# A change to a kernel

A Trainium2 kernel in Tile for eight cores. Each change is traced through the code before it is run; then its result is given, and at the end why.

## The inputs

From the reference program:

~~~python
D_MODEL = 1024
BATCH = 1
SEQ = 512
DEPTH = 2
N_A = DEPTH // 2
N_B = DEPTH - N_A
HG_HEADS = 8
HG_EXPAND = 128
HG_FDIM = HG_HEADS * HG_EXPAND
HG_HEAD_V = D_MODEL // HG_HEADS
HG_CHUNK = 64
DA_HEADS = 8
DA_HEAD_DIM = D_MODEL // (2 * DA_HEADS)
DA_V_DIM = 2 * DA_HEAD_DIM
DA_QDIM = DA_HEADS * 2 * DA_HEAD_DIM
DA_VDIM_TOTAL = DA_HEADS * DA_V_DIM
Q_BLOCK = 128
REL_BUCKETS = 32
REL_MAX_DIST = 128
D_FF = 2816
CONV_W = 3
EPS = 1e-6
kernel_name = 'yoco_hgrn2_diffattn_convffn'
_drawn_inputs = setup_float32
def setup_float32(seed: int = 0) -> dict:
    key = jax.random.key(0)
    ks = jax.random.split(key, 22)
    def nrm(k, shape, scale):
        return jax.random.normal(k, shape, jnp.float32) * scale
    def gain(k, shape):
        return 1.0 + nrm(k, shape, 0.02)
    D = D_MODEL
    return {
        'x': nrm(ks[0], (BATCH, SEQ, D), 1.0),
        'a_w_in': nrm(ks[1], (N_A, D, 3 * HG_FDIM + HG_HEADS * HG_HEAD_V), D ** -0.5),
        'a_w_out': nrm(ks[2], (N_A, HG_HEADS * HG_HEAD_V, D), (HG_HEADS * HG_HEAD_V) ** -0.5),
        'a_gnorm': gain(ks[3], (N_A, HG_HEADS * HG_HEAD_V)),
        'a_lb_logits': nrm(ks[4], (N_A + 1, HG_FDIM), 0.5),
        'b_w_q': nrm(ks[5], (N_B, D, DA_QDIM), D ** -0.5),
        'b_w_o': nrm(ks[6], (N_B, DA_VDIM_TOTAL, D), DA_VDIM_TOTAL ** -0.5),
        'b_lam_q1': nrm(ks[7], (N_B, DA_HEAD_DIM), 0.1),
        'b_lam_k1': nrm(ks[8], (N_B, DA_HEAD_DIM), 0.1),
        'b_lam_q2': nrm(ks[9], (N_B, DA_HEAD_DIM), 0.1),
        'b_lam_k2': nrm(ks[10], (N_B, DA_HEAD_DIM), 0.1),
        'b_subln': gain(ks[11], (N_B, DA_V_DIM)),
        'kv_norm': gain(ks[12], (D,)),
        'kv_w': nrm(ks[13], (D, DA_QDIM + DA_VDIM_TOTAL), D ** -0.5),
        'rel_table': nrm(ks[14], (REL_BUCKETS, DA_HEADS), 0.5),
        'norm_mix': gain(ks[15], (DEPTH, D)),
        'norm_ffn': gain(ks[16], (DEPTH, D)),
        'ffn_w_up': nrm(ks[17], (DEPTH, D, 2 * D_FF), D ** -0.5),
        'ffn_conv_w': nrm(ks[18], (DEPTH, CONV_W, 2 * D_FF), CONV_W ** -0.5),
        'ffn_conv_b': nrm(ks[19], (DEPTH, 2 * D_FF), 0.02),
        'ffn_w_down': nrm(ks[20], (DEPTH, D_FF, D), D_FF ** -0.5),
        'final_norm': gain(ks[21], (D,)),
    }
def setup_float32(seed=0):
    import zlib
    import numpy as np
    out = dict(_drawn_inputs(seed))
    spreads = {}
    factors = {'a_gnorm': 4.178,
     'b_lam_k1': 24.272,
     'b_lam_q2': 21.912,
     'b_lam_k2': 33.955,
     'b_subln': 24.53,
     'kv_norm': 4.083,
     'norm_ffn': 2.907,
     'final_norm': 7.537,
     'b_lam_q1': 8.0,
     'ffn_conv_b': 2.777}
    for name, (base, spread) in spreads.items():
        noise = np.random.default_rng([zlib.crc32(name.encode()), seed]).standard_normal(out[name].shape)
        drawn = base * np.exp(spread * noise) if base else spread * noise
        out[name] = __import__('jax').numpy.asarray(drawn.astype(out[name].dtype))
    for name, factor in factors.items():
        out[name] = (out[name] * factor).astype(out[name].dtype)
    return out
def setup_inputs():
    return {k: jnp.asarray(v).astype(jnp.bfloat16) for k, v in setup_float32(0).items()}
~~~

## The kernel

This version passes the check below.

~~~python
import math
import numpy as np
import ml_dtypes
from concourse import mybir
import concourse.bass as bass
BF = mybir.dt.bfloat16
F32 = mybir.dt.float32
HF = mybir.dt.float16
U8 = mybir.dt.uint8
ALU = mybir.AluOpType
AF = mybir.ActivationFunctionType
AX = mybir.AxisListType
EPS = 1e-6
GROUPS = [list(range(8))]
LAMBDA_INIT = 0.8 - 0.6 * math.exp(-0.3 * 1)
NEG = -1e30
MS = (128, 128, 96)
R8 = ("core_a", "core_b", "hbm")
def input_shard_spec():
    return {
        "a_gnorm": (None, R8),
        "a_lb_logits": (None, R8),
        "norm_ffn": (None, R8),
        "a_w_out": (None, None, R8),
        "b_w_q": (None, None, R8),
        "b_w_o": (None, None, R8),
        "ffn_w_down": (None, R8, None),
        "rel_table": (None, R8),
    }
def _bucket(n):
    n = max(n, 0)
    if n < 16:
        return n
    v = np.log(np.float32(max(n, 1)) / np.float32(16)) / np.float32(math.log(128 / 16))
    return min(16 + int(np.float32(v) * np.float32(16)), 31)
def _consts():
    eye = np.eye(128, dtype=np.float32)
    anti = eye[::-1].copy()
    s = np.arange(128)
    mask = ((s[:, None] <= s[None, :]) & (s[:, None] // 64 == s[None, :] // 64)).astype(np.uint8)
    onehot = np.zeros((33, 640), np.float32)
    for m in range(640):
        rel = 511 - m
        onehot[_bucket(rel) if rel >= 0 else 32, m] = 1.0
    fold = np.zeros((128, 256), np.float32)
    for p in range(128):
        fold[p, 7 + 8 * (p % 16)] = 1.0
    place = np.zeros((128, 1920), np.float32)
    place[:, 896:1024] = eye
    m4 = (s[:, None] // 4 == s[None, :] // 4).astype(np.float32)
    b = lambda a: a.astype(ml_dtypes.bfloat16)
    return dict(eye=b(eye), anti=b(anti), mask=mask, onehot=b(onehot), fold=b(fold), place=b(place), m4=m4)
def kernel(tc, ins, outs):
    nc = tc.nc
    V, A, P, T, SP = nc.vector, nc.scalar, nc.gpsimd, nc.tensor, nc.sync
    C = {k: nc.inline_tensor(v, name="kc_" + k) for k, v in _consts().items()}
    rk = nc.sync.partition_id()
    rkp = nc.gpsimd.partition_id()
    ds = bass.ds
    out_flat = outs[0][0].flatten()
    with (
        tc.sbuf_pool(name="w", bufs=1) as wp,
        tc.sbuf_pool(name="a", bufs=1) as ap_,
        tc.sbuf_pool(name="t", bufs=2) as tp,
        tc.tile_pool(name="dr", bufs=1, space=bass.MemoryType.DRAM) as dr,
        tc.tile_pool(name="psm", bufs=4, space=bass.MemoryType.PSUM) as psm,
        tc.tile_pool(name="pss", bufs=4, space=bass.MemoryType.PSUM) as pss,
    ):
        def mm():
            return psm.tile([128, 512], F32, name="mm", tag="mm")
        def sm():
            return pss.tile([128, 512], F32, name="sm", tag="sm")
        def smb():
            return pss.tile([128, 1024], BF, name="smb", tag="sm")
        xsb = wp.tile([128, 4, 1024], BF, name="xsb", tag="e0")
        xv = ins["x"][0].rearrange("(n p) d -> p n d", p=128)
        ident = wp.tile([128, 128], BF, name="ident")
        stg = wp.tile([24, 128], BF, name="stg")
        stb = wp.tile([6, 128], BF, name="stb")
        stc = wp.tile([16, 352], BF, name="stc")
        win = wp.tile([128, 4, 8, 128], BF, name="win", tag="e2")
        wiv = ins["a_w_in"][0].rearrange("(k p) (s f) -> p s k f", p=128, s=4)
        anti = wp.tile([128, 128], BF, name="anti")
        onehot = wp.tile([33, 640], BF, name="onehot")
        tab = wp.tile([33, 1], BF, name="tab")
        V.memset(tab[:], NEG)
        mask = wp.tile([128, 128], U8, name="mask")
        ones = wp.tile([128, 128], BF, name="ones")
        onesf = wp.tile([128, 256], F32, name="onesf")
        negh = wp.tile([128, 4], F32, name="negh")
        xc = wp.tile([128, 4, 128], BF, name="xc")
        cw = ins["ffn_conv_w"][:, :, :].rearrange("l t (g c) -> (l t g) c", g=2)
        cb = ins["ffn_conv_b"][:, :].rearrange("l (g c) -> (l g) c", g=2)
        lamv = wp.tile([128, 4, 64], BF, name="lamv")
        kvw = ins["kv_w"][:, :].rearrange("d (s c) -> s d c", s=2)
        def wtile(name, tag=None):
            return wp.tile([128, 8, 128], BF, name=name, tag=tag or name)
        def colw(t, src):
            SP.dma_start(out=t[:], in_=src.rearrange("(k p) c -> p k c", p=128))
        wout, wk, wq, wv, wo = wtile("wout", "e3"), wtile("wk"), wtile("wq"), wtile("wv"), wtile("wo")
        wup = [wp.tile([128, 2, 8, 352], BF, name=f"wup{l}") for l in range(2)]
        wdn = [wp.tile([128, 3, 1024], BF, name="wdn0"), None]
        def load_up(l):
            uv = ins["ffn_w_up"][l].rearrange("(k p) (g c) -> p g k c", p=128, g=2)
            for g in range(2):
                SP.dma_start(out=wup[l][:, g], in_=uv[:, g, :, ds(rk * 352, 352)])
        def load_dn(l):
            for j, m in enumerate(MS):
                SP.dma_start(out=wdn[l][0:m, j], in_=ins["ffn_w_down"][l][j * 128 : j * 128 + m, :])
        def load_in(s_):
            SP.dma_start(out=win[:, s_], in_=wiv[:, s_, :, ds(rk * 128, 128)])
        A.dma_start(out=stg[0:16, :], in_=ins["norm_mix"][:, :].rearrange("l (k p) -> (l k) p", p=128))
        A.dma_start(out=stg[16:24, :], in_=ins["kv_norm"][:].rearrange("(k p) -> k p", p=128))
        A.dma_start(out=stb[1:3, :], in_=ins["a_lb_logits"][:, :])
        A.dma_start(out=stb[0:1, :], in_=ins["a_gnorm"][:, :])
        P.dma_start(out=stc[0:12, :], in_=cw[:, ds(rkp * 352, 352)])
        P.dma_start(out=stc[12:16, :], in_=cb[:, ds(rkp * 352, 352)])
        P.dma_start(out=stb[3:4, :], in_=ins["b_subln"][:, :])
        P.dma_start(out=stb[4:6, :], in_=ins["norm_ffn"][:, :])
        identh = wp.tile([128, 128], HF, name="identh")
        P.memset(negh[:], -0.5)
        P.memset(ones[:], 1.0)
        P.memset(onesf[:], 1.0)
        SP.dma_start(out=ident[:], in_=C["eye"][:, :])
        with tc.manual_schedule(engines={mybir.EngineType.SP}):
            for n in range(2):
                SP.dma_start(out=xsb[:, n, :], in_=xv[:, n, :])
            load_in(1)
            for n in range(2, 4):
                SP.dma_start(out=xsb[:, n, :], in_=xv[:, n, :])
            load_in(0)
            load_in(2)
            SP.dma_start(out=mask[:], in_=C["mask"][:, :])
            load_in(3)
            SP.dma_start(out=xc[:], in_=xv[:, :, ds(rk * 128, 128)])
            colw(wout, ins["a_w_out"][0])
            load_up(0)
            load_dn(0)
            SP.dma_start(out=onehot[:], in_=C["onehot"][:, :])
            SP.dma_start(out=tab[0:32, :], in_=ins["rel_table"][:, :])
            SP.dma_start(out=anti[:], in_=C["anti"][:, :])
            for i, nm in enumerate(("b_lam_q1", "b_lam_k1", "b_lam_q2", "b_lam_k2")):
                SP.dma_start(out=lamv[:, i, :], in_=ins[nm][0:1, :].to_broadcast([128, 64]))
            colw(wk, kvw[0][:, ds(rk * 128, 128)])
            colw(wq, ins["b_w_q"][0])
            colw(wv, kvw[1][:, ds(rk * 128, 128)])
        fold = wp.tile([128, 256], BF, name="fold")
        m4 = wp.tile([128, 128], F32, name="m4")
        fgain = wp.tile([128, 256], BF, name="fgain")
        fg_src = ins["final_norm"][:].rearrange("(g c) -> g c", g=4)
        fg4 = wp.tile([4, 256], BF, name="fg4")
        sel4 = wp.tile([4, 128], BF, name="sel4")
        csel = nc.inline_tensor(
            (np.arange(4)[:, None] == (np.arange(128)[None, :] % 4)).astype(ml_dtypes.bfloat16), name="kc_sel4"
        )
        H2 = range(2)
        big = [[ap_.tile([128, 8, 256], HF, name=f"rx_{i}{h}") for h in H2] for i in range(5)]
        r_o, r_x1, r_y0, r_x2, r_o2 = big
        r_x3, r_f = r_x1, r_y0
        r_y1 = [t[:].rearrange("p (n g) c -> p n (g c)", n=2) for t in r_o]
        s_o, s_x1, s_x2, s_x3 = [[ap_.tile([128, 8, 2], F32, name=f"sx_{i}{h}") for h in H2] for i in range(4)]
        shared = [t for lst in (*big, s_o, s_x1, s_x2, s_x3) for t in lst]
        with tc.collective(replica_groups=GROUPS, shared_outs=[t[:] for t in shared], sems=24) as cc:
            free_sems = list(cc.sems)
            def xchg(dst, src, **pat):
                s = free_sems.pop(0)
                inc = cc.remote_dma_broadcast_einops(dst, src, remote_sem=s, **pat)
                cc.wait_inc(s, inc, acquire=[dst])
            def gather(dst, src):
                xchg(dst[:], src, repeat="R p f -> S p R f")
            def power(ss, n, dt=F32):
                r = tp.tile([128, n], dt, name=f"rs_r{n}", tag=f"rs_r{n}{dt}", bufs=4)
                P.tensor_tensor(r[:], ss, negh[:, 0:n], op=ALU.pow)
                return r
            def mean(ss, dim, n):
                t = tp.tile([128, n], F32, name=f"rs_t{n}", tag=f"rs_t{n}", bufs=3)
                V.tensor_scalar(t[:], ss, 1.0 / dim, EPS, op0=ALU.mult, op1=ALU.add)
                return t
            def bcast(r, n, name):
                ps = sm()
                for i in range(n):
                    T.matmul(ps[:, i * 128 : (i + 1) * 128], lhsT=r[:, i : i + 1].to_broadcast([128, 128]), rhs=ident[:], start=True, stop=True)
                rb = tp.tile([128, n * 128], F32, name=name, tag="rb", bufs=3)
                A.copy(rb[:], ps[:, 0 : n * 128])
                return rb
            def norm_a(recv, both=False):
                t = tp.tile([128, 2], F32, name="tot", tag="tot", bufs=3)
                V.reduce_sum(t[:], recv[:].rearrange("p r n -> p n r"), axis=AX.X)
                r = power(t[:], 2, HF)
                return r, (power(t[:], 2) if both else None)
            def send_ssq(dst, sq):
                ps = sm()
                for i in range(2):
                    T.matmul(ps[:, i : i + 1], lhsT=sq[:, i * 128 : (i + 1) * 128], rhs=ones[:, 0:1], start=True, stop=True)
                t = tp.tile([128, 2], F32, name="ssend", tag="ssend", bufs=4)
                V.tensor_scalar(t[:], ps[:, 0:2], 1.0 / 1024.0, EPS / 8.0, op0=ALU.mult, op1=ALU.add)
                gather(dst, t[:])
            vec = wp.tile([128, 128], F32, name="vec")
            col = lambda i: vec[:, i : i + 1]
            g0 = vec[:, 0:8]
            gn, subln = col(24), col(27)
            gf = [col(28), col(29)]
            vc = wp.tile([128, 3, 16], F32, name="vc")
            V.memset(vc[:], 0.0)
            convw = lambda l, j, t, g: vc[:, j, l * 6 + t * 2 + g : l * 6 + t * 2 + g + 1]
            convb = lambda l, j, g: vc[:, j, 12 + l * 2 + g : 13 + l * 2 + g]
            hT = wp.tile([128, 8, 512], HF, name="hT", tag="e1")
            ss0 = [tp.tile([128, 2], F32, name=f"ss0{h}", bufs=1) for h in H2]
            rst0, rb0 = [], []
            diag = {}
            ld = tp.tile([128, 1], F32, name="ld", bufs=1)
            lt = tp.tile([128, 1], F32, name="lt", bufs=1)
            la = wp.tile([128, 2], F32, name="la")
            lan = wp.tile([128, 1], F32, name="lan")
            scm = []
            for n in range(4):
                s_ = ap_.tile([128, 128], BF, name=f"scm{n}")
                P.memset(s_[:], 0.0)
                scm.append(s_)
            uu = {}
            for j in range(3):
                u = ap_.tile([128, 2, 514], HF, name=f"u{j}")
                P.memset(u[:, :, 0:2], 0.0)
                uu[0, j] = uu[1, j] = u
            qz = [[ap_.tile([128, 256], HF, name=f"qz{h}{c}") for c in range(2)] for h in H2]
            for h in H2:
                for c in range(2):
                    P.memset(qz[h][c][64 * (1 - c) : 64 * (1 - c) + 64, :], 0.0)
            for l in range(2):
                diag[l] = wp.tile([128, 18, 128], BF, name=f"diag{l}")
            def make_diag(l, j, eng):
                for g in range(2):
                    for t in range(3):
                        i = j * 6 + g * 3 + t
                        if eng == "P":
                            P.tensor_scalar(diag[l][:, i, :], ident[:], convw(l, j, t, g), None, op0=ALU.mult)
                        else:
                            A.activation(diag[l][:, i, :], ident[:], AF.Copy, scale=convw(l, j, t, g))
            def proj(seg, h):
                ps = mm()
                for k in range(8):
                    T.matmul(ps[:, 0:256], lhsT=win[:, seg, k, :], rhs=hT[:, k, h * 256 : (h + 1) * 256], start=(k == 0), stop=(k == 7))
                return ps
            pts = {}
            def x_t(n):
                pts[n] = smb()
                ptv = pts[n][:].rearrange("p (k t) -> p k t", k=8)
                for k in range(8):
                    T.transpose(ptv[:, k, :], xsb[:, n, k * 128 : (k + 1) * 128], ident[:])
            def x_e(n):
                ptv = pts[n][:].rearrange("p (k t) -> p k t", k=8)
                o_ = hT[:, :, n * 128 : (n + 1) * 128]
                V.tensor_tensor(o_[:, 0:5], ptv[:, 0:5], g0[:, 0:5].unsqueeze(2).to_broadcast([128, 5, 128]), op=ALU.mult)
                for k in range(5, 8):
                    A.activation(o_[:, k], ptv[:, k], AF.Copy, scale=g0[:, k : k + 1])
            def x_s(n):
                sc = ss0[n // 2][:, n % 2 : n % 2 + 1]
                jk = tp.tile([128, 1024], BF, name="junk", tag="junk")
                if n % 2:
                    V.scalar_tensor_tensor(jk[:], xsb[:, n], 1.0, xsb[:, n], op0=ALU.mult, op1=ALU.mult, accum_out=sc)
                else:
                    A.activation(jk[:], xsb[:, n], AF.Square, accum_out=sc)
            r0h = []
            def x_norm(h):
                t = mean(ss0[h][:], 1024.0, 2)
                r16 = power(t[:], 2, HF)
                rst0.append(power(t[:], 2))
                r0h.append(r16)
            th, kk, qs, eq, ek, vv, zq, zg, sgl = [], [], [], [], [], [], [], [], []
            bcum = ap_.tile([128, 512], F32, name="bcum")
            bv_ = bcum[:].rearrange("p (c t) -> p c t", t=64)
            gd = tp.tile([128, 8], F32, name="gd", bufs=1)
            G = wp.tile([128, 8], F32, name="G")
            dmid = []
            def gate_f(h):
                ps = proj(1, h)
                rb0.append(bcast(r0h[h], 2, f"rb0{h}"))
                z = tp.tile([128, 256], F32, name="zf", tag="z", bufs=4)
                V.tensor_tensor(z[:], ps[:, 0:256], rb0[h][:], op=ALU.mult)
                t = ap_.tile([128, 256], F32, name=f"th{h}")
                A.activation(t[:], z[:], AF.Tanh, scale=0.5)
                th.append(t)
            def gate_k(h):
                k_ = ap_.tile([128, 256], HF, name=f"kk{h}")
                V.tensor_scalar(k_[:], th[h][:], lan[:], la[:, 0:1], op0=ALU.mult, op1=ALU.add)
                kk.append(k_)
            def in_z(seg, h, lst):
                ps = proj(seg, h)
                z = ap_.tile([128, 256], F32, name=f"z{seg}{h}", tag=f"z{seg}{h}")
                V.tensor_tensor(z[:], ps[:, 0:256], rb0[h][:], op=ALU.mult)
                lst.append(z)
            def in_v(h):
                ps = mm()
                for n in range(2):
                    for k in range(8):
                        t0 = h * 256 + n * 128
                        T.matmul(ps[:, n * 128 : (n + 1) * 128], lhsT=hT[:, k, t0 : t0 + 128], rhs=win[:, 2, k, :], start=(k == 0), stop=(k == 7))
                for n in range(2):
                    v_ = ap_.tile([128, 128], HF, name=f"vv{h}{n}")
                    A.activation(v_[:], ps[:, n * 128 : (n + 1) * 128], AF.Copy, scale=rst0[h][:, n : n + 1])
                    vv.append(v_)
            lfs = []
            def decay_ln(h):
                lf = tp.tile([128, 256], F32, name="lf", tag="lf")
                A.activation(lf[:], th[h][:], AF.Ln, scale=la[:, 0:1], bias=la[:, 1:2])
                lfs.append(lf)
            def decay_sum(h):
                V.tensor_tensor_scan(
                    bcum[:, h * 256 : (h + 1) * 256], onesf[:], lfs[h][:],
                    0.0 if h == 0 else bcum[:, 255:256], op0=ALU.mult, op1=ALU.add,
                )
                d = tp.tile([128, 256], F32, name="dd", tag="dd")
                cs = slice(4 * h, 4 * h + 4)
                V.tensor_tensor(d[:].rearrange("p (c t) -> p c t", t=64), bv_[:, cs, :], bv_[:, cs, 31:32].to_broadcast([128, 4, 64]), op=ALU.subtract)
                V.tensor_scalar(d[:], d[:], 85.0, -85.0, op0=ALU.min, op1=ALU.max)
                dmid.append(d)
                a0, a1 = (0, 3) if h == 0 else (3, 7)
                V.tensor_tensor(gd[:, a0:a1], bv_[:, a0 + 1 : a1 + 1, 31], bv_[:, a0:a1, 31], op=ALU.subtract)
            def decay_exp(h):
                d = dmid[h]
                a0, a1 = (0, 3) if h == 0 else (3, 7)
                e2 = ap_.tile([128, 256], BF, name=f"ek{h}")
                A.activation(e2[:], d[:], AF.Exp, scale=-1.0)
                A.activation(G[:, a0:a1], gd[:, a0:a1], AF.Exp)
                e1 = ap_.tile([128, 256], BF, name=f"eq{h}")
                A.activation(e1[:], d[:], AF.Exp)
                eq.append(e1)
                ek.append(e2)
            def silu_q(h):
                q_ = ap_.tile([128, 256], HF, name=f"qs{h}")
                A.activation(q_[:], zq[h][:], AF.Silu)
                qs.append(q_)
            def silu_g(h):
                sg = ap_.tile([128, 256], HF, name=f"sgl{h}")
                A.activation(sg[:], zg[h][:], AF.Silu)
                sgl.append(sg)
            x0 = wp.tile([128, 512], F32, name="x0")
            xg0 = wp.tile([128, 512], F32, name="xg0")
            def own_x():
                pt = smb()
                for n in range(4):
                    T.transpose(pt[:, n * 128 : (n + 1) * 128], xc[:, n, :], ident[:])
                A.copy(x0[:], pt[:, 0:512])
                A.activation(xg0[:], pt[:, 0:512], AF.Copy, scale=gf[0])
            state = [None, None]
            qe, ke, hops, sbs, kts = {}, {}, {}, {}, {}
            def recur_k(h):
                ke[h] = tp.tile([128, 256], BF, name="ke", tag="ke")
                V.tensor_tensor(ke[h][:], kk[h][:], ek[h][:], op=ALU.mult)
                for n in range(2):
                    pk = smb()
                    T.transpose(pk[:, 0:128], ke[h][:, n * 128 : (n + 1) * 128], ident[:])
                    kt = kts[2 * h + n] = tp.tile([128, 128], BF, name="kt", tag="kt")
                    V.tensor_copy(kt[:], pk[:, 0:128])
            def recur_s(gnn):
                for c in range(2):
                    gc = 2 * gnn + c
                    if gc == 7:
                        continue
                    pkv = sm()
                    T.matmul(pkv[:, 0:128], lhsT=kts[gnn][c * 64 : c * 64 + 64, :], rhs=vv[gnn][c * 64 : c * 64 + 64, :], start=True, stop=True)
                    U = tp.tile([128, 128], F32, name="U", tag="U", bufs=3)
                    if gc == 0:
                        V.tensor_copy(U[:], pkv[:, 0:128])
                    else:
                        V.scalar_tensor_tensor(U[:], state[0][:], G[:, gc - 1 : gc], pkv[:, 0:128], op0=ALU.mult, op1=ALU.add)
                    state[0] = U
                    Sb = sbs[gc] = tp.tile([128, 128], BF, name="Sb", tag="Sb", bufs=7)
                    V.tensor_scalar_mul(Sb[:], U[:], G[:, gc : gc + 1])
            def recur_q(h):
                qe[h] = tp.tile([128, 256], BF, name="qe", tag="qe")
                V.tensor_tensor(qe[h][:], qs[h][:], eq[h][:], op=ALU.mult)
                hops[h] = mm()
                for n in range(2):
                    sl = slice(n * 128, (n + 1) * 128)
                    ps = sm()
                    T.matmul(ps[:, 0:128], lhsT=ke[h][:, sl], rhs=qe[h][:, sl], start=True, stop=True)
                    V.copy_predicated(scm[2 * h + n][:], mask[:], ps[:, 0:128])
            def recur_o(h):
                ops = hops[h]
                for n in range(2):
                    gnn = 2 * h + n
                    sl = slice(n * 128, (n + 1) * 128)
                    T.matmul(ops[:, sl], lhsT=vv[gnn][:], rhs=scm[gnn][:], start=True, stop=False)
                    for c in range(2):
                        gc = 2 * gnn + c
                        if gc > 0:
                            cs = slice(n * 128 + c * 64, n * 128 + c * 64 + 64)
                            T.matmul(ops[:, cs], lhsT=sbs[gc - 1][:], rhs=qe[h][:, cs], start=False, stop=(c == 1))
            def recur_out(h):
                sq = tp.tile([128, 256], BF, name="sq", tag="sq")
                A.activation(sq[:], hops[h][:, 0:256], AF.Square)
                og = ap_.tile([128, 256], HF, name=f"og{h}", tag=f"og{h}")
                V.scalar_tensor_tensor(og[:], hops[h][:, 0:256], gn, sgl[h][:], op0=ALU.mult, op1=ALU.mult)
                send_ssq(s_o[h], sq)
                gather(r_o[h], og[:])
            vecb = wp.tile([128, 24], F32, name="vecb")
            def foldw(w, c0):
                for k in range(0, 8, 2):
                    P.tensor_tensor(w[:, k : k + 2, :].bitcast(HF), w[:, k : k + 2, :], vecb[:, c0 + k : c0 + k + 2].unsqueeze(2).to_broadcast([128, 2, 128]), op=ALU.mult)
            x1 = [ap_.tile([128, 256], F32, name=f"x1{h}") for h in H2]
            rbo, xs1 = {}, {}
            def mix_norm(h):
                rbo[h] = norm_a(s_o[h])[0]
            def mix(h):
                ps = mm()
                for k in range(8):
                    T.matmul(ps[:, 0:256], lhsT=wout[:, k, :], rhs=r_o[h][:, k, :], start=(k == 0), stop=(k == 7))
                rb = bcast(rbo[h], 2, f"rbo{h}")
                t1 = tp.tile([128, 256], F32, name="t1", tag="t1")
                V.tensor_tensor(t1[:], ps[:, 0:256], rb[:], op=ALU.mult)
                V.tensor_tensor(x1[h][:], t1[:], x0[:, h * 256 : (h + 1) * 256], op=ALU.add)
                sq = tp.tile([128, 256], BF, name="sq", tag="sq")
                A.activation(sq[:], x1[h][:], AF.Square)
                xs = xs1[h] = ap_.tile([128, 256], HF, name=f"xs1{h}")
                V.scalar_tensor_tensor(xs[:], t1[:], gf[0], xg0[:, h * 256 : (h + 1) * 256], op0=ALU.mult, op1=ALU.add)
                gather(r_x1[h], xs[:])
                return lambda: send_ssq(s_x1[h], sq)
            rbf, hhs = {}, {}
            def ffn_norm(l, h, rs):
                rbf[l, h] = norm_a(rs)[0]
            ups = {}
            def up(l, h, j, g):
                m = MS[j]
                rx = (r_x1, r_x3)[l][h]
                if g == 0:
                    ups[j] = mm()
                psv = ups[j][:].rearrange("p (g t) -> p g t", g=2)
                for k in range(8):
                    T.matmul(psv[0:m, g, :], lhsT=wup[l][:, g, k, j * 128 : j * 128 + m], rhs=rx[:, k, :], start=(k == 0), stop=(k == 7))
                if g == 1 and j == 0:
                    rbf[l, h] = bcast(rbf[l, h], 2, f"rbf{l}{h}")
                if g == 1:
                    u, rb = uu[l, j], rbf[l, h]
                    V.tensor_tensor(u[0:m, :, 2 + h * 256 : 258 + h * 256], psv[0:m], rb[0:m].unsqueeze(1).to_broadcast([m, 2, 256]), op=ALU.mult)
            def conv(l, h, j):
                m, u = MS[j], uu[l, j]
                cp = sm()
                cpv = cp[:].rearrange("p (g t) -> p g t", g=2)
                for g in range(2):
                    for t in range(3):
                        T.matmul(cpv[0:m, g, :], lhsT=diag[l][0:m, j * 6 + g * 3 + t, 0:m], rhs=u[0:m, g, h * 256 + t : h * 256 + t + 256], start=(t == 0), stop=(t == 2))
                sg = tp.tile([128, 256], HF, name="sgf", tag="sgf", bufs=3)
                A.activation(sg[0:m], cpv[0:m, 0, :], AF.Silu, bias=convb(l, j, 0)[0:m])
                hj = ap_.tile([128, 256], HF, name=f"hh{l}{h}{j}", tag=f"hh{h}{j}")
                V.scalar_tensor_tensor(hj[0:m], cpv[0:m, 1, :], convb(l, j, 1)[0:m], sg[0:m], op0=ALU.add, op1=ALU.mult)
                hhs[l, h, j] = hj
            x2 = [ap_.tile([128, 256], F32, name=f"x2{h}") for h in H2]
            ysa = wp.tile([128, 2, 8, 256], HF, name="ysa", tag="e0")
            def down0(h):
                ys = ysa[:, h]
                for s2 in range(4):
                    ps = mm()
                    psv = ps[:].rearrange("p (g t) -> p g t", g=2)
                    for si in range(2):
                        for j, m in enumerate(MS):
                            c0 = (2 * s2 + si) * 128
                            T.matmul(psv[:, si, :], lhsT=wdn[0][0:m, j, c0 : c0 + 128], rhs=hhs[0, h, j][0:m], start=(j == 0), stop=(j == 2))
                    if s2 % 2:
                        V.tensor_copy(ys[:, 2 * s2 : 2 * s2 + 2, :], psv)
                    else:
                        A.copy(ys[:, 2 * s2 : 2 * s2 + 2, :], psv)
                xchg(r_y0[h][:], ys, rearrange="R p S f -> S p R f")
            bt = wp.tile([128, 512], BF, name="bt")
            brow = wp.tile([1, 640], BF, name="brow")
            nlam = wp.tile([128, 1], F32, name="nlam")
            sgain = wp.tile([128, 1], F32, name="sgain")
            def attn_params():
                for c0, w_ in ((0, 512), (512, 128)):
                    ps = sm()
                    T.matmul(ps[0:1, 0:w_], lhsT=tab[:], rhs=onehot[:, c0 : c0 + w_], start=True, stop=True)
                    V.tensor_copy(brow[:, c0 : c0 + w_], ps[0:1, 0:w_])
                bdr = dr.tile([1, 640], BF, name="bdr")
                A.dma_start(out=bdr[:], in_=brow[:])
                base = bdr[:]
                A.dma_start(out=bt[:], in_=bass.AP(tensor=base.tensor, offset=base.offset, ap=[[1, 128], [1, 512]]))
            def attn_lam():
                lp = tp.tile([128, 2, 64], F32, name="lp", bufs=1)
                lv4 = lamv[:].rearrange("p (a b) c -> p a b c", b=2)
                V.tensor_tensor(lp[:], lv4[:, :, 0, :], lv4[:, :, 1, :], op=ALU.mult)
                ls = tp.tile([128, 2], F32, name="ls", bufs=1)
                V.reduce_sum(ls[:], lp[:], axis=AX.X)
                le = tp.tile([128, 2], F32, name="le", bufs=1)
                A.activation(le[:], ls[:], AF.Exp)
                V.tensor_tensor(nlam[:], le[:, 1:2], le[:, 0:1], op=ALU.subtract)
                V.tensor_scalar(nlam[:], nlam[:], LAMBDA_INIT, 0.0, op0=ALU.subtract, op1=ALU.add)
                V.tensor_scalar(sgain[:], subln, 1.0 - LAMBDA_INIT, 0.0, op0=ALU.mult, op1=ALU.add)
            def sum0(h):
                ps = sm()
                for k in range(8):
                    T.matmul(ps[:, 0:256], lhsT=ident[:], rhs=r_y0[h][:, k, :], start=(k == 0), stop=(k == 7))
                xs = ap_.tile([128, 256], HF, name=f"xs2{h}")
                V.tensor_tensor(xs[:], ps[:, 0:256], x1[h][:], op=ALU.add)
                gather(r_x2[h], xs[:])
                V.tensor_tensor(x2[h][:], ps[:, 0:256], x1[h][:], op=ALU.add)
                sq = tp.tile([128, 256], BF, name="sq", tag="sq")
                A.activation(sq[:], x2[h][:], AF.Square)
                return lambda: send_ssq(s_x2[h], sq)
            kT = wp.tile([128, 512], HF, name="kT")
            av, ra = [], {}
            x3b, xg2 = {}, {}
            oraw, osq = {}, {}
            WKV = {}
            def attn_norm(h):
                ra[h] = norm_a(s_x2[h], True)
            def attn_in(h, mid=None):
                rx = r_x2[h]
                wk_, wq_, wv_ = [w[:].bitcast(HF) for w in (wk, wq, wv)]
                ps = mm()
                for k in range(8):
                    T.matmul(ps[:, 0:256], lhsT=wk_[:, k, :], rhs=rx[:, k, :], start=(k == 0), stop=(k == 7))
                for k in range(8):
                    T.matmul(ps[:, 256:512], lhsT=wq_[:, k, :], rhs=rx[:, k, :], start=(k == 0), stop=(k == 7))
                if mid:
                    mid()
                r16, r = ra[h]
                rb = bcast(r16, 2, f"rba{h}")
                for c in range(2):
                    pr = slice(64 * c, 64 * c + 64)
                    V.tensor_tensor(qz[h][c][pr, :], ps[pr, 256:512], rb[pr, :], op=ALU.mult)
                V.tensor_tensor(kT[:, h * 256 : (h + 1) * 256], ps[:, 0:256], rb[:], op=ALU.mult)
                ps = mm()
                for n in range(2):
                    for k in range(8):
                        T.matmul(ps[:, n * 128 : (n + 1) * 128], lhsT=rx[:, k, n * 128 : (n + 1) * 128], rhs=wv_[:, k, :], start=(k == 0), stop=(k == 7))
                for n in range(2):
                    v_ = ap_.tile([128, 128], BF, name=f"av{h}{n}")
                    A.activation(v_[:], ps[:, n * 128 : (n + 1) * 128], AF.Copy, scale=r[:, n : n + 1])
                    av.append(v_)
                osq[h] = tp.tile([128, 2], F32, name="oss", tag="oss")
            sav = {}
            def attn_s(h, n):
                i = 2 * h + n
                W = (i + 1) * 128
                sps = [mm(), mm()]
                mx = tp.tile([128, 2], F32, name="mx", tag="mx")
                l_ = tp.tile([128, 2], F32, name="l_", tag="l_")
                pe = []
                for c in range(2):
                    T.matmul(sps[c][:, 0:W], lhsT=anti[:], rhs=bt[:, 512 - W : 512], start=True, stop=False)
                    T.matmul(sps[c][:, 0:W], lhsT=qz[h][c][:, n * 128 : (n + 1) * 128], rhs=kT[:, 0:W], start=False, stop=True)
                    V.tensor_reduce(mx[:, c : c + 1], sps[c][:, 0:W], axis=AX.X, op=ALU.max, negate=True)
                    p_ = tp.tile([128, 512], BF, name=f"pe{c}", tag=f"pe{c}")
                    A.activation(p_[:, 0:W], sps[c][:, 0:W], AF.Exp, bias=mx[:, c : c + 1], accum_out=l_[:, c : c + 1])
                    pe.append(p_)
                sav[h, n] = (pe, l_)
            def attn_t(h, n):
                i = 2 * h + n
                W = (i + 1) * 128
                pe, l_ = sav[h, n]
                aT = []
                for c in range(2):
                    aps = smb()
                    for j in range(i + 1):
                        T.transpose(aps[:, j * 128 : (j + 1) * 128], pe[c][:, j * 128 : (j + 1) * 128], ident[:])
                    t = tp.tile([128, 512], BF, name="aT", tag=f"aT{c}")
                    if c:
                        A.copy(t[:, 0:W], aps[:, 0:W])
                    else:
                        V.tensor_copy(t[:, 0:W], aps[:, 0:W])
                    aT.append(t)
                rl = tp.tile([128, 2], F32, name="rl", tag="rl")
                V.reciprocal(rl[:], l_[:])
                V.tensor_tensor(rl[:, 1:2], rl[:, 1:2], nlam[:], op=ALU.mult)
                sav[h, n] = (aT, rl)
            def attn_v(h, n):
                i = 2 * h + n
                aT, rl = sav[h, n]
                ops = sm()
                for c in (1, 0):
                    for j in range(i + 1):
                        T.matmul(ops[:, c * 128 : (c + 1) * 128], lhsT=aT[c][:, j * 128 : (j + 1) * 128], rhs=av[j][:], start=(j == 0), stop=(j == i))
                o2 = tp.tile([128, 128], F32, name="o2", tag="o2")
                V.tensor_scalar_mul(o2[:], ops[:, 128:256], rl[:, 1:2])
                ob = tp.tile([128, 128], F32, name="ob", tag="ob", bufs=3)
                V.scalar_tensor_tensor(ob[:], ops[:, 0:128], rl[:, 0:1], o2[:], op0=ALU.mult, op1=ALU.add)
                jk = tp.tile([128, 128], BF, name="jk2", tag="jk2")
                A.activation(jk[:], ob[:], AF.Square, accum_out=osq[h][:, n : n + 1])
                oraw[h, n] = ob
            def attn_out(h):
                ro = power(mean(osq[h][:], 128.0, 2)[:], 2)
                og = ap_.tile([128, 256], HF, name=f"og2{h}")
                ps = pss.tile([128, 1024], HF, name="smh", tag="sm")
                for n in range(2):
                    on = tp.tile([128, 128], HF, name="on", tag="on")
                    V.tensor_scalar_mul(on[:], oraw[h, n][:], ro[:, n : n + 1])
                    T.transpose(ps[:, n * 128 : (n + 1) * 128], on[:], identh[:])
                A.activation(og[:], ps[:, 0:256], AF.Copy, scale=sgain[:])
                gather(r_o2[h], og[:])
            def attn_x(h):
                g2 = ap_.tile([128, 256], F32, name=f"xg2{h}", tag=f"z3{h}")
                A.activation(g2[:], x2[h][:], AF.Copy, scale=gf[1])
                xg2[h] = g2
            def attn_proj(h):
                ps = mm()
                for k in range(8):
                    T.matmul(ps[:, 0:256], lhsT=wo[:, k, :], rhs=r_o2[h][:, k, :], start=(k == 0), stop=(k == 7))
                xs = ap_.tile([128, 256], HF, name=f"xs3{h}")
                V.scalar_tensor_tensor(xs[:], ps[:, 0:256], gf[1], xg2[h][:], op0=ALU.mult, op1=ALU.add)
                gather(r_x3[h], xs[:])
                xb = ap_.tile([128, 256], HF, name=f"x3b{h}")
                V.tensor_tensor(xb[:], ps[:, 0:256], x2[h][:], op=ALU.add)
                x3b[h] = xb
                sq = tp.tile([128, 256], BF, name="sq", tag="sq")
                A.activation(sq[:], xb[:], AF.Square)
                return lambda: send_ssq(s_x3[h], sq)
            ysb = wp.tile([128, 2, 2, 1024], HF, name="ysb", tag="e1")
            def down1(h):
                ys = ysb[:, h]
                sel = lambda t, m, n: t[0:m, n::2]
                for n in range(2):
                    for c in range(2):
                        ps = mm()
                        cs = slice(c * 512, (c + 1) * 512)
                        T.matmul(ps[:], lhsT=sel(x3b[h], 128, n), rhs=place[:, cs], start=True, stop=False)
                        for j, m in enumerate(MS):
                            T.matmul(ps[:], lhsT=sel(hhs[1, h, j], m, n), rhs=wdn[1][0:m, j, cs], start=False, stop=(j == 2))
                        if c:
                            V.tensor_copy(ys[:, n, cs], ps[:])
                        else:
                            A.copy(ys[:, n, cs], ps[:])
                xchg(r_y1[h], ys, rearrange="R (S i) n c -> S (R i) n c")
            def final(h):
                ps = sm()
                for n in range(2):
                    for g in range(4):
                        o = 7 - (4 * n + g)
                        T.matmul(ps[:, 0:256], lhsT=fold[:, o : o + 128], rhs=r_y1[h][:, n, g * 256 : (g + 1) * 256], start=(n == 0 and g == 0), stop=(n == 1 and g == 3))
                jk = tp.tile([128, 256], BF, name="jk3", tag="jk3")
                fs = tp.tile([128, 1], F32, name="fs", tag="fs")
                A.activation(jk[:], ps[:, 0:256], AF.Square, accum_out=fs[:])
                p2 = sm()
                T.matmul(p2[:, 0:1], lhsT=m4[:], rhs=fs[:], start=True, stop=True)
                rf = power(mean(p2[:, 0:1], 1024.0, 1)[:], 1)
                fo = ap_.tile([128, 256], HF, name=f"fo{h}", tag=f"og{h}")
                V.scalar_tensor_tensor(fo[:].bitcast(BF), ps[:, 0:256], rf[:], fgain[:], op0=ALU.mult, op1=ALU.mult)
                gather(r_f[h], fo[:])
                SP.dma_start(
                    out=out_flat.rearrange("(h r p c) -> h p r c", h=2, r=8, p=128)[h], in_=r_f[h][:].bitcast(BF)
                )
            def conv_cols():
                vps = smb()
                for j, m in enumerate(MS):
                    T.transpose(vps[0:m, j * 32 : j * 32 + 16], stc[:, j * 128 : j * 128 + m], ident[0:16, 0:16])
                    V.tensor_copy(vc[0:m, j, :], vps[0:m, j * 32 : j * 32 + 16])
            def param_cols():
                vps = smb()
                T.transpose(vps[:, 0:24], stg[:], ident[0:24, 0:24])
                V.tensor_copy(vec[:, 0:24], vps[:, 0:24])
                P.tensor_copy(identh[:], ident[:])
            def param_cols2():
                vps = smb()
                T.transpose(vps[:, 0:6], stb[:], ident[0:6, 0:6])
                V.tensor_copy(vec[:, 24:30], vps[:, 0:6])
                V.tensor_tensor(ld[:], col(25), col(26), op=ALU.subtract)
                A.activation(lt[:], ld[:], AF.Tanh, scale=0.5)
                V.tensor_scalar(la[:, 0:1], lt[:], -0.25, 0.25, op0=ALU.mult, op1=ALU.add)
                V.tensor_scalar(la[:, 1:2], la[:, 0:1], -1.0, 1.0, op0=ALU.mult, op1=ALU.add)
                V.tensor_scalar(lan[:], la[:, 0:1], -1.0, 0.0, op0=ALU.mult, op1=ALU.add)
            def kv_gain():
                V.tensor_copy(vecb[:], vec[:, 0:24])
                V.tensor_scalar(vecb[:, 8:16], vecb[:, 8:16], 0.125, 0.0, op0=ALU.mult, op1=ALU.add)
            def late_loads():
                V.tensor_copy(wo[0:1, 0, 0:1], xs1[1][0:1, 0:1])
                colw(wo, ins["b_w_o"][0])
                load_up(1)
                load_dn(1)
                SP.dma_start(out=place[:], in_=C["place"][:, ds((7 - rk) * 128, 1024)])
                SP.dma_start(out=fold[:], in_=C["fold"][:, :])
                SP.dma_start(out=m4[:], in_=C["m4"][:, :])
                SP.dma_start(out=fg4[:], in_=fg_src)
                SP.dma_start(out=sel4[:], in_=csel[:, :])
            ET = mybir.EngineType
            with tc.manual_schedule(engines={ET.PE, ET.DVE, ET.Activation, ET.Pool, ET.SP}):
                param_cols()
                x_t(0)
                x_t(1)
                x_s(0)
                x_e(0)
                x_s(1)
                x_e(1)
                x_norm(0)
                x_t(2)
                x_t(3)
                x_s(2)
                x_e(2)
                x_e(3)
                x_s(3)
                x_norm(1)
                gate_f(0)
                gate_f(1)
                param_cols2()
                A.preload_act_table_set("natural_log_exp_and_others")
                decay_ln(0)
                gate_k(0)
                decay_sum(0)
                in_z(0, 0, zq)
                decay_ln(1)
                conv_cols()
                make_diag(0, 0, "P")
                make_diag(0, 1, "P")
                make_diag(0, 2, "P")
                in_z(0, 1, zq)
                gate_k(1)
                decay_exp(0)
                decay_sum(1)
                in_v(0)
                in_v(1)
                decay_exp(1)
                A.preload_act_table_set("silu_and_others")
                recur_k(0)
                in_z(3, 0, zg)
                silu_q(0)
                recur_s(0)
                in_z(3, 1, zg)
                silu_q(1)
                recur_s(1)
                silu_g(0)
                recur_q(0)
                silu_g(1)
                recur_o(0)
                recur_k(1)
                recur_s(2)
                recur_out(0)
                recur_q(1)
                recur_s(3)
                recur_o(1)
                recur_out(1)
                own_x()
                mix_norm(0)
                q0 = mix(0)
                q0()
                kv_gain()
                mix_norm(1)
                q1 = mix(1)
                up(0, 0, 0, 0)
                q1()
                ffn_norm(0, 0, s_x1[0])
                up(0, 0, 0, 1)
                ffn_norm(0, 1, s_x1[1])
                foldw(wk, 16)
                foldw(wq, 8)
                foldw(wv, 16)
                make_diag(1, 0, "P")
                place = wp.tile([128, 1024], BF, name="place", tag="e3")
                wdn[1] = wp.tile([128, 3, 1024], BF, name="wdn1", tag="e2")
                late_loads()
                up(0, 0, 1, 0)
                up(0, 0, 1, 1)
                conv(0, 0, 0)
                up(0, 0, 2, 0)
                up(0, 0, 2, 1)
                conv(0, 0, 1)
                up(0, 1, 0, 0)
                up(0, 1, 0, 1)
                conv(0, 0, 2)
                up(0, 1, 1, 0)
                down0(0)
                make_diag(1, 1, "P")
                up(0, 1, 1, 1)
                conv(0, 1, 0)
                attn_params()
                up(0, 1, 2, 0)
                up(0, 1, 2, 1)
                conv(0, 1, 1)
                q0 = sum0(0)
                conv(0, 1, 2)
                q0()
                make_diag(1, 2, "P")
                attn_norm(0)
                down0(1)
                A.preload_act_table_set("exp_and_others")
                attn_lam()
                attn_in(0)
                attn_x(0)
                attn_s(0, 0)
                attn_s(0, 1)
                attn_t(0, 0)
                q1 = sum0(1)
                attn_t(0, 1)
                q1()
                attn_v(0, 0)
                attn_v(0, 1)
                def mid():
                    attn_out(0)
                    attn_norm(1)
                attn_in(1, mid)
                attn_x(1)
                attn_s(1, 0)
                attn_s(1, 1)
                attn_t(1, 0)
                q0 = attn_proj(0)
                attn_t(1, 1)
                A.preload_act_table_set("silu_and_others")
                q0()
                attn_v(1, 0)
                attn_v(1, 1)
                ffn_norm(1, 0, s_x3[0])
                ps = sm()
                T.matmul(ps[:, 0:256], lhsT=sel4[:], rhs=fg4[:], start=True, stop=True)
                V.tensor_copy(fgain[:], ps[:, 0:256])
                up(1, 0, 0, 0)
                attn_out(1)
                up(1, 0, 0, 1)
                up(1, 0, 1, 0)
                up(1, 0, 1, 1)
                q1 = attn_proj(1)
                conv(1, 0, 0)
                q1()
                up(1, 0, 2, 0)
                up(1, 0, 2, 1)
                conv(1, 0, 1)
                ffn_norm(1, 1, s_x3[1])
                up(1, 1, 0, 0)
                conv(1, 0, 2)
                up(1, 1, 0, 1)
                down1(0)
                up(1, 1, 1, 0)
                up(1, 1, 1, 1)
                conv(1, 1, 0)
                up(1, 1, 2, 0)
                up(1, 1, 2, 1)
                conv(1, 1, 1)
                conv(1, 1, 2)
                final(0)
                down1(1)
                final(1)
~~~

## The check

Each version is built for the chip and then run in the instruction-level simulator with its race detector on. The run must end, and the outputs must be finite and agree with the reference within bounds. A version can fail by a data race, a semaphore race, a deadlock, NaN or inf, wrong values, a read of memory that it has not written, or a refusal by the build. The simulator fills memory that was never written with NaN and refuses most reads of bytes that still belong to an earlier tile. Tile gives a tile its slot at its first write; tiles of one tag take their slots in the order in which the code first writes them, while other ready work may be reordered; a deadlock over slots is found when the kernel is built.

## Change 1, to the kernel above

~~~diff
--- before.py
+++ after.py
@@ -141,9 +141,6 @@
             SP.dma_start(out=anti[:], in_=C["anti"][:, :])
             for i, nm in enumerate(("b_lam_q1", "b_lam_k1", "b_lam_q2", "b_lam_k2")):
                 SP.dma_start(out=lamv[:, i, :], in_=ins[nm][0:1, :].to_broadcast([128, 64]))
-            colw(wk, kvw[0][:, ds(rk * 128, 128)])
-            colw(wq, ins["b_w_q"][0])
-            colw(wv, kvw[1][:, ds(rk * 128, 128)])
         fold = wp.tile([128, 256], BF, name="fold")
         m4 = wp.tile([128, 128], F32, name="m4")
         fgain = wp.tile([128, 256], BF, name="fgain")
@@ -295,6 +292,10 @@
                     for k in range(8):
                         t0 = h * 256 + n * 128
                         T.matmul(ps[:, n * 128 : (n + 1) * 128], lhsT=hT[:, k, t0 : t0 + 128], rhs=win[:, 2, k, :], start=(k == 0), stop=(k == 7))
+                vps_[h] = ps
+            vps_ = {}
+            def out_v(h):
+                ps = vps_[h]
                 for n in range(2):
                     v_ = ap_.tile([128, 128], HF, name=f"vv{h}{n}")
                     A.activation(v_[:], ps[:, n * 128 : (n + 1) * 128], AF.Copy, scale=rst0[h][:, n : n + 1])
@@ -641,8 +642,9 @@
             def conv_cols():
                 vps = smb()
                 for j, m in enumerate(MS):
-                    T.transpose(vps[0:m, j * 32 : j * 32 + 16], stc[:, j * 128 : j * 128 + m], ident[0:16, 0:16])
-                    V.tensor_copy(vc[0:m, j, :], vps[0:m, j * 32 : j * 32 + 16])
+                    T.transpose(vps[0:m, j * 16 : j * 16 + 16], stc[:, j * 128 : j * 128 + m], ident[0:16, 0:16])
+                V.tensor_copy(vc[:, 0:2, :].rearrange("p j c -> p (j c)"), vps[:, 0:32])
+                V.tensor_copy(vc[0:96, 2, :], vps[0:96, 32:48])
             def param_cols():
                 vps = smb()
                 T.transpose(vps[:, 0:24], stg[:], ident[0:24, 0:24])
@@ -661,7 +663,10 @@
                 V.tensor_copy(vecb[:], vec[:, 0:24])
                 V.tensor_scalar(vecb[:, 8:16], vecb[:, 8:16], 0.125, 0.0, op0=ALU.mult, op1=ALU.add)
             def late_loads():
-                V.tensor_copy(wo[0:1, 0, 0:1], xs1[1][0:1, 0:1])
+                V.tensor_copy(wk[0:1, 0, 0:1], xs1[1][0:1, 0:1])
+                colw(wk, kvw[0][:, ds(rk * 128, 128)])
+                colw(wq, ins["b_w_q"][0])
+                colw(wv, kvw[1][:, ds(rk * 128, 128)])
                 colw(wo, ins["b_w_o"][0])
                 load_up(1)
                 load_dn(1)
@@ -684,46 +689,48 @@
                 x_t(3)
                 x_s(2)
                 x_e(2)
+                x_s(3)
                 x_e(3)
-                x_s(3)
                 x_norm(1)
                 gate_f(0)
                 gate_f(1)
                 param_cols2()
                 A.preload_act_table_set("natural_log_exp_and_others")
-                decay_ln(0)
-                gate_k(0)
-                decay_sum(0)
                 in_z(0, 0, zq)
-                decay_ln(1)
                 conv_cols()
                 make_diag(0, 0, "P")
                 make_diag(0, 1, "P")
                 make_diag(0, 2, "P")
+                gate_k(0)
                 in_z(0, 1, zq)
                 gate_k(1)
+                decay_ln(0)
+                decay_sum(0)
+                decay_ln(1)
+                in_v(0)
+                decay_sum(1)
                 decay_exp(0)
-                decay_sum(1)
-                in_v(0)
                 in_v(1)
                 decay_exp(1)
                 A.preload_act_table_set("silu_and_others")
+                out_v(0)
                 recur_k(0)
                 in_z(3, 0, zg)
                 silu_q(0)
                 recur_s(0)
                 in_z(3, 1, zg)
-                silu_q(1)
                 recur_s(1)
                 silu_g(0)
                 recur_q(0)
-                silu_g(1)
+                silu_q(1)
+                out_v(1)
                 recur_o(0)
+                recur_out(0)
                 recur_k(1)
                 recur_s(2)
-                recur_out(0)
                 recur_q(1)
                 recur_s(3)
+                silu_g(1)
                 recur_o(1)
                 recur_out(1)
                 own_x()
~~~

### Trace

1. The diff, hunk by hunk.
 - SP block: removes the loads of `wk`, `wq`, `wv` from the early manual block.
 - `in_v`: split; matmuls remain and `vps_[h] = ps` is stored; new `out_v(h)` does the two scaled copies into `vv`. Touches tag "mm" (4 slots, PSUM).
 - `conv_cols`: transposes go to columns j*16 of a "sm" slot; three copies become two, one over `vps[:, 0:32]`, one over `vps[0:96, 32:48]`.
 - `late_loads`: the gate copy writes `wk` in place of `wo`; loads of wk, wq, wv are added ahead of wo.
 - Schedule: x_s(3)/x_e(3) swapped; decay, gate_k(0), in_v, out_v, silu, recur_out moved.

2. `late_loads` and `foldw`. Who writes `wk` before its first read? In the schedule, after `ffn_norm(0, 1, s_x1[1])` the code runs `foldw(wk, 16)`, `foldw(wq, 8)`, `foldw(wv, 16)`, then `make_diag(1, 0, "P")`, the two tile calls, then `late_loads()`. The hunks leave these lines alone: the last hunk ends at `own_x()`, and foldw comes after it. The reads in foldw are `P.tensor_tensor(w[:, k : k + 2, :].bitcast(HF), w[:, k : k + 2, :], ...)`, in place. The only remaining writers of wk, wq, wv are the gate copy (wk) and colw in late_loads, both later in program order.

3. Could Tile order the load before foldw? Dependencies are tracked from access history in trace order, so a DMA traced after foldw is a write after a read and waits for foldw. The read in foldw at k=0 has no earlier write: `wk` is `wtile("wk")`, tag "wk", one slot, and no memset. The first access by foldw(wk) reads `wk[:, 0:2, :]`, 128 partitions by 256 bf16, never written. The same instruction also writes the tile, so slot assignment at a first write can occur there; the read is still of unwritten bytes. Each of 4 trips (k=0,2,4,6) on three tiles reads unwritten memory.

4. Is there another definition of the names? `wout, wk, wq, wv, wo = wtile("wout", "e3"), wtile("wk"), ...` is the only one; `attn_in` uses `wk[:].bitcast(HF)`. `place` takes "e3" and `wdn[1]` "e2", neither of them wk. So no other tile supplies bytes under these names. Further consequence, were it to go on: late_loads then overwrites the folded HF bits with raw bf16 values, and attn_in reads them as HF, giving wrong projections. The unwritten read comes first.

5. Does a build refusal precede it? A read of an unwritten tile may be met at the build or by the simulator; the printed rules say memory never written is NaN-filled and list "a read of memory that it has not written" as a failure. The in-place instruction names the tile as both input and output. Either way the category is an unwritten read, unless the NaN itself is reported downstream. Pool's operands are all SBUF, so its lack of PSUM access is no issue.

6. `in_v`/`out_v` slots. Tag "mm" has 4 slots. Order of mm tiles around it: gate_f(0), gate_f(1), in_z(0,0), in_z(0,1), in_v(0), in_v(1), in_z(3,0), in_z(3,1), then hops[0]. in_v(0) reuses gate_f(0)'s slot and in_v(1) gate_f(1)'s; both were read by z multiplies earlier. in_z(3,0), in_z(3,1) reuse the slots of in_z(0,0), in_z(0,1), read by V before. hops[0] in recur_q(0) is the ninth tile and finds a free slot at the latest once in_v(0)'s is released after out_v(0), which is ahead of recur_k(0). hops[1] in recur_q(1) finds one at the latest once in_v(1)'s is released after out_v(1); out_v(1) comes before recur_o(0), so before it. No cycle.

7. `vv` indices. out_v(0) appends vv[0], vv[1] before recur_s(0), recur_s(1), which read vv[0], vv[1]. out_v(1) appends vv[2], vv[3] before recur_s(2). recur_o(0) reads vv[0:2]. The list indices hold at trace time. `vps_ = {}` is bound after `def in_v` but before any call, so the closure finds it.

8. `conv_cols`. Trips j=0,1,2 write columns 0-16, 16-32, 32-48 of a bf16 "sm" tile, with m = 128, 128, 96. The copy `vps[:, 0:32]` reads 128 partitions written by j=0 and 1; `vps[0:96, 32:48]` reads the j=2 output. Sixteen 2-byte slots start at bytes 0, 32, 64, all 4-byte aligned with even counts, so each transpose pair is an aligned word, as the Trainium skill's PSUM page requires. The transposes never accumulate, so clearing bits is harmless. `vc[:, 0:2, :]` flattens to 32 contiguous F32. This closes.

9. Schedule moves. decay_sum(0) needs lfs[0] from decay_ln(0), just ahead. decay_sum(1) needs lfs[1] and bcum column 255; both precede it. decay_exp(0) reads dmid[0] and gd[0:3], written; decay_exp(1) follows decay_sum(1). gate_k needs `la`, `lan` from param_cols2, earlier. Tags "lf" and "dd" have 2 buffers for 2 tiles each.

10. silu and recur order. recur_q(0) needs qs[0], ready from silu_q(0). recur_out(0) needs sgl[0], from silu_g(0), ahead. recur_q(1) reads qs[1], and silu_q(1) precedes it; recur_out(1) reads sgl[1], silu_g(1) precedes it. "kt" has 2 slots: recur_k(1) takes them after recur_s(0), recur_s(1). "Sb" has 7 slots for 7 tiles. recur_out(0) now runs before recur_k(1), after recur_o(0) completes hops[0]; its "sm" tile is freed at once. x_s(3) before x_e(3) are independent, on V and A. These close.

11. Weighing. The reordering, PSUM slot and transpose changes hold. The fault is certain on every schedule: foldw is traced before late_loads, and late_loads is now the only writer of wq and wv and the first loader of wk, so Pool reads never-written bytes. Wrong values and NaN follow only behind that read. The forecast is a failure by a read of unwritten memory.

Verdict before the run: it reads memory that it has not written, or goes out of bounds (chance of passing: 3 in 100).

### Result

The version read memory that it had not written, or went out of bounds.

~~~text
concourse.bass_interp.WorkerFailure: Worker process crashed during simulation: 4 (exit code 1), 5 (exit code 1)
Worker 4 raised RuntimeError: Attempt to read data for sbuf tensor wk_132 (id: 22) accessed memory that's uninitialized
(The other workers' errors are in this exception's `raised`, and on stderr.)
~~~

## Trying a fix

Step 3 found this fault. The message's `wk_132` is the tile `wk`, which `foldw(wk, 16)` reads before `late_loads()` loads it; `wq` and `wv` have the same slip. The three folds must follow their loads and precede `attn_in(0)`; moving them keeps the loads late.

~~~diff
--- before.py
+++ after.py
@@ -746,11 +746,11 @@
                 up(0, 0, 0, 1)
                 ffn_norm(0, 1, s_x1[1])
-                foldw(wk, 16)
-                foldw(wq, 8)
-                foldw(wv, 16)
                 make_diag(1, 0, "P")
                 place = wp.tile([128, 1024], BF, name="place", tag="e3")
                 wdn[1] = wp.tile([128, 3, 1024], BF, name="wdn1", tag="e2")
                 late_loads()
+                foldw(wk, 16)
+                foldw(wq, 8)
+                foldw(wv, 16)
                 up(0, 0, 1, 0)
                 up(0, 0, 1, 1)
~~~

Each fold now follows its `colw` load in program order, so Pool waits for that load, and `attn_in(0)` still reads folded HF bits. `vecb` is ready from `kv_gain()`. Pool may stand waiting before later work, but the loads wait only for `xs1[1]` and earlier uses, so no cycle forms. Tile sizes are unchanged. What remains is a fault elsewhere in the change that the first one hid, such as in the merged copies of `conv_cols`; none is apparent. Chance of passing: 90 in 100.

The patched version passed the check.

The run confirms that folds issued after `late_loads()` read loaded weights; the patched version was not run on a chip. The patch cures the fault and keeps the loads late. It gives up running the folds ahead of `late_loads()`: Pool now waits for the three loads before its later work, though `make_diag(1, 0, "P")` stays in front. The moves in the rest of the change passed only together, so none is proven alone.

## Why change 1 failed

Tile orders conflicting accesses to a tile as the code issues them, so a load issued after a reader waits for that reader and cannot feed it. The check asks for an earlier write. Before the change, the `colw` calls in the early SP block supplied it.

A chip would be harmed too: the folds would work on leftover bytes, and the later loads would leave raw bf16 weights for `attn_in` to read as HF. That follows from the code; it was not run.

The trace in hindsight. The forecast was right, and steps 2 and 3 decided it. Steps 2 and 11 count too few writers: `foldw` itself writes `wk`, `wq` and `wv` in place. Each of its instructions reads its bytes before it writes them, so the conclusion stands. Step 10 is sound, and step 6's nine "mm" tiles recount correctly. Step 1's "three copies become two" matches the three trips over `MS`, so it holds.

The result settles step 5's doubt: the build accepted the kernel and the simulator refused the read. The wrong values of step 4 were never reached. Steps 6 to 10 are supported by the patched version, which keeps those edits and passed.

To carry over. When a change moves a load into a later helper, find every reader of that tile, in-place updates included, and check that the helper's call comes before the first of them in the issue order.
